# A change to a kernel

A Trainium2 kernel in raw Bass. Each change is traced through the code before it is run; then its result is given, and at the end why.

## The inputs

From the reference program:

~~~python
D_MODEL = 1024
BATCH = 1
SEQ = 256
DEPTH = 2
CTX_LEN = 256
GRID_W = 64
N_HEADS = 16
HEAD_DIM = D_MODEL // N_HEADS
D_FF = 2816
N_MIXERS = 2
NA_KH_MAX = 8
NA_KW = 16
NA_QC = 16
NA_KBW = 2 * NA_KW
CONV_W = 3
ROPE_BASE = 10000.0
N_MOD = 9
N_NA_LAYERS = (DEPTH + N_MIXERS - 1) // N_MIXERS
N_CONV_LAYERS = DEPTH // N_MIXERS
DN_ALPHA = (2.0 * DEPTH) ** 0.25
DN_BETA = (8.0 * DEPTH) ** -0.25
LN_EPS = 1e-6
N_META = 16
CHUNK = 128
PAD = CHUNK
ROPE_THETA = 10000.0
EPS = 1e-6
LB_FLOOR = 1e-30
RET_HEADS = 4
RET_DK = 128
RET_DV = 256
HG_HEADS = 8
HG_DK = 128
HG_DV = 128
DA_HEADS = 8
DA_DH = 64
DA_DV = 2 * DA_DH
N_BRANCH = 3
BRANCH_WIDTH = 1024
Q_BLOCK = 128
MASK_VALUE = -1e30
RET_QK_W = RET_HEADS * RET_DK
RET_V_W = RET_HEADS * RET_DV
HG_K_W = HG_HEADS * HG_DK
HG_V_W = HG_HEADS * HG_DV
DA_QK_W = DA_HEADS * 2 * DA_DH
DA_V_W = DA_HEADS * DA_DV
IN_WIDTH = sum(IN_SPLITS)
F32 = jnp.float32
_drawn_inputs = setup_inputs
def setup_inputs(seed=0):
    out = dict(first_inputs(seed))
    for name, value in second_inputs(seed + 1).items():
        if name != "x":
            out[name + "_2"] = value
    return out
def setup_inputs(seed=0):
    import zlib
    import numpy as np
    out = dict(_drawn_inputs(seed))
    spreads = {}
    factors = {'na_rpb': 26.951,
     'hg_lb_2': 13.119,
     'da_subln_g_2': 4.827,
     'norm_ffn_g_2': 2.842,
     'ffn_conv_b_2': 5.51,
     'norm_final_g_2': 8.114}
    for name, (base, spread) in spreads.items():
        noise = np.random.default_rng([zlib.crc32(name.encode()), seed]).standard_normal(out[name].shape)
        drawn = base * np.exp(spread * noise) if base else spread * noise
        out[name] = jnp.asarray(drawn.astype(out[name].dtype))
    for name, factor in factors.items():
        out[name] = (out[name] * factor).astype(out[name].dtype)
    return out
~~~

## The kernel

This version passes the check below. Parts that the changes do not touch are left out, as marked.

~~~python
from contextlib import ExitStack
import math
import numpy as np
import concourse.bass as bass
from concourse import mybir
F32 = mybir.dt.float32
F32R = mybir.dt.float32r
I32 = mybir.dt.int32
ALU = mybir.AluOpType
ACT = mybir.ActivationFunctionType
AX = mybir.AxisListType
P = 128
D = 1024
KT = D // P
F = 2816
FT = F // P
SEQ = 256
CTX = 256
N_META = 16
T1 = SEQ + CTX
T2 = N_META + SEQ
DEPTH = 2
PW = 512
UW = 256
NSLOT = 4
SHALLOW = ((0, 4), (4, 4))
DEEP = ((0, 4), (4, 4), (8, 4), (12, 4), (16, 3), (19, 3))
ADA = DEPTH * 9 * D // PW
# ... lines 29 to 35 stand in the diff
HH = 8
DH = 8
ALPHA = (2.0 * DEPTH) ** 0.25
EPS = 1e-6
IN_W = 13312
TURN = 4
# ... lines 42 to 44 left out
COLS = {}
_at = 0
for _name, _n in (("c", 2 * KT), ("ada_b", DEPTH * 9 * KT), ("ln_g", DEPTH * 3 * KT), ("ln_b", DEPTH * 3 * KT),
                  ("mix_g", DEPTH * KT), ("ffn_g", DEPTH * KT), ("final_g", KT), ("sc_w", 3 * KT),
                  ("conv_w", DEPTH * 3 * 2 * FT), ("conv_b", DEPTH * 2 * FT), ("hg_lb", DEPTH * KT),
                  ("subln", DEPTH), ("lam", DEPTH * 4)):
    COLS[_name] = _at
    _at += _n
NCOL = _at
# ... lines 54 to 90 left out
    for key, dim in (("_r", 128), ("_d", 64)):
# ... lines 92 to 116 left out
def gemm_steps(w):
    steps = []
    def add(name, units, src, layer=0, t0=0, T=SEQ, kch=SHALLOW, unroll=False):
        steps.append(dict(name=name, units=units, src=src, layer=layer, t0=t0, T=T, kch=kch, unroll=unroll))
    def plain(ap, col0=0):
        v = ap.rearrange("(k p) n -> p k n", p=P)
        def src(u, k0, nk):
# ... lines 124 to 127 left out
    def paired(ap, first, second):
        v = ap.rearrange("(k p) n -> p k n", p=P)
        def src(u, k0, nk):
# ... lines 131 to 155 left out
    for layer in range(DEPTH):
        w_in = w["w_in_2"][layer]
        for n, kinds in enumerate(((("store", 4, 0, 0), ("store", 4, 1024, 8), ("gate", 4, 2048, 16)),
# ... lines 159 to 161 left out
            for kind, units, at, tile in kinds:
# ... lines 163 to 168 left out
                steps[-1]["rope"] = {0: {1: (0, 1), 2: (2, 3), 3: (4, 5)}, 1024: {0: (6, 7)},
                                     7168: {u: (2 * u - 2, 2 * u - 1) for u in range(1, 8)}}.get(at, {})
                steps[-1]["values"] = {2048: 0, 6144: 1, 7168: 2}.get(at)
# ... lines 172 to 179 left out
        add("conv", FT, paired(w["w_ffn_in_2"][layer], 0, F), layer, t0=needed(layer), T=T2)
# ... lines 181 to 183 left out
    U, S = 0, 0
    for s in steps:
        s["U0"], s["S0"] = U, S
        U += s["units"]
# ... lines 188 to 199 stand in the diff
    ctx = ExitStack()
    with ctx:
        def sem(name):
            return ctx.enter_context(nc.semaphore(name))
        base = 16512
        arena = nc.sbuf_usable_end - 64
        class Region:
            def __init__(self, at):
                self.at = at
            def take(self, name, shape, dt=F32):
                off = (self.at + 31) // 32 * 32
                size = 4 * int(np.prod(shape[1:]))
                self.at = off + size
                assert self.at <= arena, (name, self.at, arena)
                return nc.alloc_sbuf_tensor_at(name, shape, dt, offset=off)
        R = Region(base)
        raw = R.take("raw", [P, NSLOT, 4, UW])
        high = R.take("high", [P, NSLOT, 4, UW], F32R)
        low = R.take("low", [P, NSLOT, 4, UW], F32R)
        x_at = R.at
        X = R.take("X", [P, KT, T1])
        cols = R.take("cols", [P, NCOL])
# ... lines 222 to 226 left out
        rs_at = (R.at + 31) // 32 * 32
        RS = R.take("RS", [P, 2, T1])
        epsc = R.take("epsc", [P, 2])
        dst = R.take("dst", [P, 4, 4])
        common_end = R.at
        A = Region(common_end)
        XX = A.take("XX", [P, 2, KT, T1], F32R)
        XH, XL = XX[:, 0, :, :], XX[:, 1, :, :]
        xl_at = A.at - 4 * KT * T1
        ACC = Region(xl_at).take("ACC", [P, T1])
        inner = A.at
        GG = A.take("GG", [P, 2, FT, T1], F32R)
        GH, GL = GG[:, 0, :, :], GG[:, 1, :, :]
        GU = Region(inner).take("GU", [P, 4, T1])
        A2 = Region(inner)
        TC = A2.take("TC", [P, KT, T1])
        TQ = A2.take("TQ", [P, KT, T1])
        E1 = Region(A.at)
        e1_at = (A.at + 31) // 32 * 32
        SG = E1.take("SG", [P, 2, T1])
# ... lines 247 to 263 stand in the diff
        NV = A4.take("NV", [P, 4, D])
        NVT = A4.take("NVT", [P, KT, T1])
        TBZ = A4.take("TBZ", [P, NH * 6 * GRID_W + CTX])
        TB = TBZ[:, 0:NH * 6 * GRID_W].rearrange("p (h j c) -> p h j c", j=6, c=GRID_W)
        NT = Region(A4.at - 4 * (NH * 6 * GRID_W + CTX) - 4 * KT * T1)
        SB = NT.take("SB", [P, 4, T1])
        PT = NT.take("PT", [P, 4, T1])
        SB2 = Region(e1_at).take("SB2", [P, 2, T1])
        nst = A4.take("nst", [P, 6, 4])
        A5 = Region(inner + 2 * 4 * FT * T1 // 2)
        UP = A5.take("UP", [P, KT, SEQ + 2])
        CV = A5.take("CV", [P, KT, SEQ])
        A5.at = max(A5.at, e1_end)
        con2 = Region(arena // 32 * 32 - 4 * NC2 - 32).take("con2", [P, NC2])
        B = Region(common_end)
        H = B.take("H", [P, KT, T2])
        NHh = B.take("NHh", [P, KT, T2], F32R)
        nhl_at = B.at
        NHl = B.take("NHl", [P, KT, T2], F32R)
        SQ = Region(nhl_at).take("SQ", [P, KT, T2])
        b_inner = B.at
        Y = B.take("Y", [P, KT, T2])
        oh_at = B.at
        OH = B.take("OH", [P, KT, T2], F32R)
# ... lines 288 to 291 left out
        MI = B.take("MI", [P, 24, T2])
        MJ = B.take("MJ", [P, 8, T2])
        MG = B.take("MG", [P, 8, T2])
        assert B.at <= arena - 4 * NC2 - 96
        QB = Region(oh_at).take("QB", [P, KT, T2])
        QB1 = Region(x_at).take("QB1", [P, KT, T2])
        DEC = Region(x_at).take("DEC", [P, 3 * RH, T2])
        GR1 = Region(x_at + 4 * KT * T2).take("GR1", [P, 6, T2])
        GR2 = Region(con1_at + 4 * P).take("GR2", [P, 2, T2])
        GR = Region(x_at).take("GR", [P, KT, T2])
        AM = Region(ol_at).take("AM", [P, KT, T2])
        B2 = Region(b_inner)
        G2H = B2.take("G2H", [P, FT, T2], F32R)
        G2L = B2.take("G2L", [P, FT, T2], F32R)
        CB = B2.take("CB", [P, 4, T2])
        SG2 = B2.take("SG2", [P, 4, T2])
        assert B2.at <= arena - 4 * NC2 - 96
        TN = Region(b_inner).take("TN", [P, KT, T2])
        PS = ctx.enter_context(nc.psum_tensor("PS", [P, 8, PW], F32))
# ... lines 311 to 315 left out
        s_raw = [sem(f"raw_slot{q}_loaded") for q in range(NSLOT)]
        s_part = [sem(f"ada_slot{q}_loaded") for q in range(len(parts_at))]
        s_raw0 = [sem(f"raw_first_panel{n}_loaded") for n in range(ADA_FIRST)]
        s_high = sem("high_chunks")
# ... lines 320 to 325 stand in the diff
        s_added = sem("high_products_added")
        s_gb = sem("conv_hidden_ready")
        s_hh = sem("hidden_high")
        s_hl = sem("hidden_low")
        s_adarow = sem("ada_row_ready")
# ... lines 331 to 333 left out
        s_adacols = sem("ada_columns_turned")
# ... lines 335 to 350 left out
        s_res = sem("residual_ready")
        s_chain = sem("dve_chain")
# ... lines 353 to 372 left out
        def ahead(s, i, p):
            nch = len(s["kch"])
            for c in range(nch):
                S = s["S0"] + 2 * nch * i + nch * p + c + NSLOT
                nk = s["kch"][c + NSLOT][1] if c + NSLOT < nch else 4
                yield S, slot_of(s, p, c), nk, not isinstance(S, int) or S < n_chunks
        def behind(eng, s, split, epilogue, second=None, between=None, after=None, ahead_of=None):
            def two(i, first=False):
                for p in range(2):
# ... lines 382 to 386 left out
                    if first and not p and between:
# ... lines 388 to 397 left out
            if not s.get("begun"):
# ... lines 399 to 405 left out
        def unit_of(S):
            s = next(s for s in reversed(steps) if s["S0"] <= S)
            return s["U0"] + (S - s["S0"]) // len(s["kch"])
        def previous(A):
            return next((B for B in range(A - 1, -1, -1) if part_slot[B] == part_slot[A]), None)
# ... lines 411 to 421 stand in the diff
        def flat(ap):
            return ap.rearrange("p a t -> p (a t)")
        def bc(ap, n):
            return bass.AP(ap.tensor, ap.offset, [ap.ap[0], [0, n], *ap.ap[1:]])
# ... lines 426 to 435 left out
        SUM_BANK, VAR_BANK, COL_BANK, ROW_BANK = 4, 5, 5, 6
        def bank(p, j, n=1):
            return PS[:, 2 * p + j:2 * p + j + n, :]
        def ones_pair(b, src, T, v):
            for k in (2 * v, 2 * v + 1):
                last = nc.tensor.matmul(PS[:, b, 0:T], ones[:], src[:, k, 0:T], start=(k == 0), stop=(k == KT - 1))
# ... lines 442 to 563 left out
        def tail_logs(act, layer, n, half):
# ... lines 565 to 572 left out
            src = PS[:, 2 + 2 * half:4 + 2 * half, :].rearrange("p b (h t) -> p (b h) t", h=2)
# ... lines 574 to 598 left out
        def values_pe(pe, s, n):
            t0, wd = CHUNKS[n]
            src = (MI[:, 8:16, :], MJ, MI[:, 16:24, :])[s["values"]]
# ... lines 602 to 615 left out
        def rope_pe(pe, s, tiles, freed):
            first = rope_first(s)
            rot = cc("rot_d" if s["at"] == 7168 else "rot_r", P)
            pe.wait_ge(s_free, freed)
            for u in tiles:
                if first + u >= 2:
                    pe.wait_ge(s_rope1, first + u - 1)
                nc.tensor.matmul(PS[:, 6 + u % 2, 0:T2], rot, MI[:, u, :], start=True, stop=True).then_inc(s_rot, 1)
        def rope_dve(dve, s, tiles):
            first = rope_first(s)
            sin = cc("sin_d" if s["at"] == 7168 else "sin_r")
            for u in tiles:
                dve.wait_ge(s_rot, first + u + 1)
                if u >= 2:
                    dve.wait_ge(s_rope2, first + u - 1)
                nc.vector.tensor_tensor(EX[:, u % 2, :], PS[:, 6 + u % 2, 0:T2], sin,
                                        ALU.mult).then_inc(s_rope1, 1)
            for u in tiles:
                dve.wait_ge(s_rope1, first + u + 1)
                dve.wait_ge(s_ropec, first + u + 1)
                nc.vector.tensor_tensor(MI[:, u, :], MI[:, u, :], EX[:, u % 2, :], ALU.add).then_inc(s_rope2, 1)
        def rope_pool(pool, s, n):
            first = rope_first(s)
            cos = cc("cos_d" if s["at"] == 7168 else "cos_r")
            for u in range(n):
                pool.wait_ge(s_rot, first + u + 1)
# ... lines 642 to 836 left out
        def da_act(act, layer, early_split, early_gate):
# ... lines 838 to 846 left out
            for t in range(DU + 7):
# ... lines 848 to 876 left out
                if t in DA_FILLS:
                    x = DA_FILLS.index(t)
                    if x % 2:
                        act.wait_ge(s_chunk, merge_step(layer, 2)["S0"] + x + 5)
# ... lines 881 to 1194 left out
        def hg_dve(dve, link, layer, early_split, early_gate):
# ... lines 1196 to 1210 left out
            def pick_level(n, c):
# ... lines 1212 to 1214 left out
                parts = [(c * P, P, PS[:, level_banks(n, c):level_banks(n, c) + 2, :])]
# ... lines 1216 to 1218 left out
                for t0, wd, src in parts:
                    src = src.rearrange("p a (h t) -> p (a h) t", t=wd)
# ... lines 1221 to 1297 left out
        def na_values_act(act, h):
            n, a = divmod(h, 2)
            act.wait_ge(s_nvt, h + 1)
            nc.scalar.copy(NV[:, n, a * PW:(a + 1) * PW], PS[:, SUM_BANK, :]).then_inc(s_nvc, 1)
# ... lines 1302 to 1319 left out
        def na_pe(pe, U_end):
# ... lines 1321 to 1325 left out
            for j in range(NU // 2 + 3):
                if j == 1:
                    pe.wait_ge(s_nvc, KT)
                    pe.wait_ge(s_mod, ADA // TURN)
# ... lines 1330 to 1459 left out
        def rms_act(act, m):
# ... lines 1461 to 1464 left out
            nc.scalar.activation(RS[:, 1, 0:T2], RS[:, 0, 0:T2], ACT.Exp, scale=-0.5).then_inc(s_rrd, 1)
# ... lines 1466 to 1469 left out
        def rms_dve(dve, m, name, layer):
# ... lines 1471 to 1476 left out
            for k in range(KT):
                out = s_rmod if m < 4 else s_modd_final
                nc.vector.scalar_tensor_tensor(TN[:, k, :], H[:, k, :], col(name, layer * KT + k),
                                               RS[:, 1, 0:T2], ALU.mult, ALU.mult).then_inc(out, 1)
# ... lines 1481 to 1486 left out
        def _(sp):
            def ada_src(n, c):
                layer, i = divmod(n, ADA // DEPTH)
                v = w["ada_w"][layer].rearrange("(k p) n -> p k n", p=P)
                return [v[:, 2 * c + x, PW * i:PW * i + PW] for x in range(2)]
            def load(dst, loaded, parts):
                for src, ks, ns in parts:
                    sp.dma_start(dst[:, ks, ns], src).then_inc(loaded, 16)
            def load_ada(dst, loaded, n, c):
                for x, src in enumerate(ada_src(n, c)):
                    d = dst[:, 2 * x:2 * x + 2, :].rearrange("p a n -> p (a n)")
                    sp.dma_start(d, src).then_inc(loaded, 16)
# ... lines 1499 to 1510 stand in the diff
                for c, (k0, nk) in enumerate(s["kch"]):
                    S, slot = S0 + c, slot_of(s, p, c)
                    if not isinstance(S, int) or S >= NSLOT:
                        sp.wait_ge(s_low, S + 1)
                    if not isinstance(S, int) or S:
                        load(raw[:, slot], s_raw[slot], s["src"](u, k0, nk))
                    for A in issued_after(S):
                        load_part(A)
            for n in (0, 2, 1, 3):
                if n == 1:
                    load(raw[:, 0], s_raw[0], steps[0]["src"](0, *SHALLOW[0]))
                for c in range(4):
                    load_ada(raw0[:, 4 * FIRST_PLACE[n] + c], s_raw0[n], n, c)
            for s in steps:
                nch = len(s["kch"])
                if rolled(s):
                    with sp.Fori(0, s["units"] // 2) as i:
                        for p in range(2):
                            load_unit(s, 2 * i + p, p, s["S0"] + nch * (2 * i + p))
                else:
                    for u in range(s["units"]):
                        load_unit(s, u, u % 2, s["S0"] + nch * u)
            sp.wait_ge(s_modd_final, KT)
            sp.dma_start(out_d, TN[:, :, N_META:T2]).then_inc(s_out, 16)
            sp.wait_ge(s_out, 16)
        @block.tensor
        def _(pe):
            for _ in range(4):
                pe.sem_inc(s_chunk, 1)
            norms = rmss = 0
            def ada_part(n, c):
                t, x = divmod(n, TURN)
                if n < ADA_FIRST:
                    src = raw0[:, 4 * FIRST_PLACE[n] + c]
                    if c == 0:
                        pe.wait_ge(s_raw0[n], 128)
                    rows, first, final = ROW_BANK + n % 2, n < 2, n >= 2
                else:
                    A = 4 * (n - ADA_FIRST) + c
                    src = parts_at[part_slot[A]]
                    pe.wait_ge(s_part[part_slot[A]], 32 * part_slot[:A + 1].count(part_slot[A]))
                    if x == 0 and c == 0:
                        pe.wait_ge(s_adarow, max(1, t - 1))
                    rows, first, final = ROW_BANK + t % 2, x == 0, x == TURN - 1
                for y in range(2):
                    k = 2 * c + y
                    h, g = divmod(k, 4)
                    last = nc.tensor.matmul(PS[32 * g:32 * g + 32, rows, :],
                                            SCW[:, k, SC0 - 2 * x:SC0 - 2 * x + 32],
# ... lines 1560 to 1565 stand in the diff
                    pe.wait_ge(s_mod, t)
                else:
                    pe.wait_ge(s_mod0, 1)
                if pairs_done[0]:
                    pe.wait_ge(s_nr1, pairs_done[0])
                turns_done[0] = t + 1
                ada_fold().then_inc(s_adacols, 1)
            def ada_fold():
                for j in range(4):
                    last = nc.tensor.matmul(PS[:, COL_BANK, 2 * TURN * j:2 * TURN * (j + 1)],
                                            adarow[:, j * P:(j + 1) * P], con1[:, C1["fold"]:C1["fold"] + 2 * TURN],
# ... lines 1577 to 1579 left out
            for n in (0, 2, 1, 3):
# ... lines 1581 to 1584 left out
                for c in range(4):
                    ada_part(n, c)
            def early_chunk(s, x):
                u, c = divmod(x, 2)
                S, b = s["S0"] + x, early_bank(s["n"], u)
                pe.wait_ge(s_low, S + 5)
# ... lines 1591 to 1602 left out
                last.then_inc(s_chunk, 1)
            def early_piece(s, i):
# ... lines 1605 to 1607 left out
                pe.wait_ge(s_low, s["S0"] + x + 5)
# ... lines 1609 to 1617 left out
                if j:
                    last.then_inc(s_chunk, 1)
                elif c:
                    last.then_inc(s_filled, 1)
            for n_step, s in enumerate(steps):
# ... lines 1623 to 1635 left out
                def rows_ready(u, c, k_end):
# ... lines 1637 to 1640 left out
                    if len(s["kch"]) > 2:
                        pe.wait_ge(s_hl, s["hid0"] + 2 - FT + k_end)
                    if name == "add" and len(s["kch"]) == 2:
                        pe.wait_ge(s_yl, 2 * s["layer"] + c + 1)
                    if name == "res" and s["r"] == 1 and s["layer"]:
                        pe.wait_ge(s_hl, s["hid0"] + 2 * c)
                def gemm_unit(u, p, S, slot0):
                    kch = s["kch"]
                    for c, (k0, nk) in enumerate(kch):
                        pe.wait_ge(s_low, S + c + 5)
# ... lines 1651 to 1655 left out
                        slot = (slot0 + c) % NSLOT
                        for j in range(2):
                            if isinstance(S, int) and S + c == 0 and j == 1:
                                ada_columns(0)
                            out = bank(p, j)[:, :, t0:T].rearrange("p a n -> p (a n)")
                            for k in range(nk):
                                if name in ("glu", "v", "cgate") and (rolled(s) or not u) and j == 0:
                                    pe.wait_ge(s_xl, KT * norms + k0 + k + 1)
                                if s.get("after_rms") and (rolled(s) or not u) and j == 0 and k % 2 == 0:
                                    pe.wait_ge(s_rxl, 4 * (rmss - 1) + (k0 + k) // 2 + 1)
                                wh = high[:, slot, k, j * P:(j + 1) * P]
                                wl = low[:, slot, k, j * P:(j + 1) * P]
                                xh, xl = mh[:, k0 + k, t0:T], ml[:, k0 + k, t0:T]
                                begin, end = k0 + k == 0, c == len(kch) - 1 and k == nk - 1
                                if wide(s, u):
                                    two = bank(p, j).rearrange("p a (x n) -> p (a x) n", x=2)
                                    both = (XX if mh is XH else GG)[:, :, k0 + k, 0:T]
# ... lines 1673 to 1677 left out
                                        last = nc.tensor.matmul(two, wh, both, start=False, stop=end)
                                    continue
                                nc.tensor.matmul(out, wh, xh, start=begin, stop=False)
                                nc.tensor.matmul(out, wh, xl, start=False, stop=False)
# ... lines 1682 to 1688 stand in the diff
                            na_values_pe(pe, s["halves"][u])
                def sum_pair(v):
                    pe.wait_ge(s_acc, 5 * (norms + 1))
                    nc.tensor.matmul(PS[:, SUM_BANK, 0:T], ones[:], row_acc(T), start=True, stop=False)
# ... lines 1693 to 1695 left out
                if rolled(s):
                    with pe.Fori(0, s["units"] // 2) as i:
                        for p in range(2):
                            gemm_unit(2 * i + p, p, s["S0"] + nch * (2 * i + p), slot_of(s, p, 0))
                else:
                    if s.get("norm") and norms == 0:
                        pe.wait_ge(s_ones, 1)
                    for u in range(s.get("begun", 0), s["units"]):
                        gemm_unit(u, u % 2, s["S0"] + nch * u, slot_of(s, u % 2, 0))
                        if s["U0"] + u - 1 in turn_unit:
                            ada_columns(turn_unit.index(s["U0"] + u - 1))
                        if s.get("at") == 9216 and u == 1:
                            lambda_pe(pe, s["layer"])
                        if s.get("at") == 7168 and u == 0:
                            pe.wait_ge(s_lame, s["layer"] + 1)
                        if s.get("values") is not None and u < 3:
# ... lines 1712 to 1714 left out
                if s.get("norm"):
                    sum_pair(3).then_inc(s_sum, 1)
                    keep_busy(pe, 3)
                    if norms == 0:
                        pe.wait_ge(s_mod, sum(U is None or U + 1 < U_end for U in turn_unit))
# ... lines 1720 to 1759 left out
        def _(act):
            norms = rmss = 0
            def split_high(S, slot, nk):
                act.wait_ge(s_raw[slot], 8 * (S - slot) + 32)
                act.wait_ge(s_chunk, S + 1)
                nc.scalar.copy(high[:, slot, 0:nk, :], raw[:, slot, 0:nk, :]).then_inc(s_high, 1)
# ... lines 1766 to 1778 left out
            def residual_rows(m, T):
                for k in range(KT):
# ... lines 1781 to 1783 left out
                    nc.scalar.activation(dst, TC[:, k, 0:T], ACT.Identity, bias=sm("xb")[:, k:k + 1],
                                         scale=sm("xg")[:, k:k + 1]).then_inc(s_res, 1)
# ... lines 1786 to 1790 left out
            nc.scalar.activation(scf[:, 0:2 * KT], cin, ACT.Sigmoid).then_inc(s_silu, 1)
# ... lines 1792 to 1799 left out
            def early_sigmoid(u, s):
# ... lines 1801 to 1811 left out
                act.wait_ge(s_chunk, s["S0"] + 2 * u + 6)
                nc.scalar.activation(merge_room(s["n"], u), PS[:, b:b + 2, 0:T2], ACT.Sigmoid).then_inc(s_act, 1)
            def early_logits(s):
                b = early_bank(1, 0)
                act.wait_ge(s_chunk, s["S0"] + 6)
                nc.scalar.copy(merge_room(1, 0), PS[:, b:b + 2, 0:T2]).then_inc(s_logits, 1)
            for n_step, s in enumerate(steps):
                name, T = s["name"], s["T"]
                def epilogue(u, p):
                    U = s["U0"] + u
                    done = s["S0"] + len(s["kch"]) * (u + 1) + 4
                    if name == "glu" and wide(s, u):
                        act.wait_ge(s_chunk, done)
                        ps = bank(p, 0, 2).rearrange("p a (x n) -> p a x n", x=2)
                        nc.scalar.copy(gate_sums(p), ps[:, :, 1, :]).then_inc(s_act, 1)
                    elif name == "glu":
                        act.wait_ge(s_hl, s["hid0"] + u + 1)
                        act.wait_ge(s_chunk, done)
                        nc.scalar.activation(SG[:, p:p + 1, 0:T], bank(p, 0)[:, :, 0:T],
                                             ACT.Sigmoid).then_inc(s_act, 1)
                    elif name == "cgate":
                        act.wait_ge(s_chunk, done)
                        act.wait_ge(s_free, U + 1)
                        nc.scalar.copy(SG[:, p:p + 1, 0:T], bank(p, 0)[:, :, 0:T]).then_inc(s_act, 1)
                    elif name in ("gate", "mgate"):
                        act.wait_ge(s_chunk, done)
# ... lines 1838 to 1840 left out
                    elif name == "forget":
                        act.wait_ge(s_chunk, done)
# ... lines 1843 to 1846 left out
                    elif name == "conv":
                        if not isinstance(u, int) or u:
                            conv_high(u - 1, 1 - p)
                        act.wait_ge(s_chunk, done)
# ... lines 1851 to 1859 left out
                def second(u, p):
                    U = s["U0"] + u
                    if name == "glu":
                        act.wait_ge(s_free, U + 3)
                        if wide(s, u):
                            act.wait_ge(s_hl, s["hid0"] + u + 1)
# ... lines 1866 to 1868 left out
                        nc.scalar.copy(GH[:, bass.ds(u, 1), 0:T], SG[:, p:p + 1, 0:T]).then_inc(s_hh, 1)
                    elif name == "bgate":
                        act.wait_ge(s_free, U + 3)
                        nc.scalar.copy(GH[:, bass.ds(2 * u, 2), 0:T],
                                       SG[:, p, :].rearrange("p (a t) -> p a t", a=2)).then_inc(s_hh, 1)
# ... lines 1874 to 1879 left out
                if name == "cgate":
                    act.wait_ge(s_hl, s["hid0"] + 2)
# ... lines 1882 to 1909 left out
                if s.get("norm"):
# ... lines 1911 to 1919 left out
                    nc.scalar.activation(RS[:, 1, 0:T], RS[:, 0, 0:T], ACT.Exp, scale=-0.5).then_inc(s_rdev, 1)
# ... lines 1921 to 1929 left out
                    if norms == 6:
                        act.wait_ge(s_res, 6 * KT + KT)
# ... lines 1932 to 1954 left out
        def _(dve):
            chain = [0]
            def link(ins):
                chain[0] += 1
                ins.then_inc(s_chain, 1)
                dve.wait_ge(s_chain, chain[0])
            norms = rmss = 0
            for _ in range(4):
                dve.sem_inc(s_low, 1)
            for _ in range(2):
                dve.sem_inc(s_free, 1)
            def split_low(S, slot, nk):
# ... lines 1967 to 1972 stand in the diff
                return [mod[:, c, at + x * KT:at + (x + 1) * KT] for x in range(3)]
            def columns(m):
                layer, r = divmod(m, 3)
                ng = layer * 3 + r - 1
# ... lines 1977 to 1982 left out
            def norm_vectors(m):
                if m < 5:
                    dve.wait_ge(s_mod, (6 * (m + 1) + 3) // TURN + 1)
                    columns(m + 1)
                al = ALPHA if m < 5 else 1.0
# ... lines 1988 to 1994 stand in the diff
                for k in range(4 * hf, 4 * hf + 4):
                    for c in range(T // SEQ):
                        t = slice(c * SEQ, (c + 1) * SEQ)
                        last = nc.vector.tensor_scalar(TQ[:, k, t], src[:, k, t], sm("ag", c)[:, k:k + 1],
# ... lines 1999 to 2005 left out
            def scaled(k, T):
                for c in range(T // SEQ):
                    t = slice(c * SEQ, (c + 1) * SEQ)
                    last = nc.vector.scalar_tensor_tensor(TQ[:, k, t], TC[:, k, t], sm("ag", c)[:, k:k + 1],
                                                          RS[:, 1, t], ALU.mult, ALU.mult)
# ... lines 2011 to 2018 left out
            def first_columns(hf):
                k = slice(4 * hf, 4 * hf + 4)
                for c in range(2):
                    shift, scale, _ = vectors(0, c)
                    nc.vector.tensor_scalar(sm("ag", c)[:, k], scale[:, k], 1.0, None, ALU.add)
# ... lines 2024 to 2030 stand in the diff
            def ada_turns(U):
                if U in turn_unit:
                    ada_rows(turn_unit.index(U))
                if U - 1 in turn_unit:
                    ada_modulation(turn_unit.index(U - 1))
            def ada_modulation(t):
                dve.wait_ge(s_adacols, t + 1)
                ada_biased(t, slice(0 if t else 1, TURN, 1 if t else 2)).then_inc(s_mod, 1)
            def ada_biased(t, panels):
                parts = PS[:, COL_BANK, 0:8 * TURN].rearrange("p (j x c) -> p c x j", j=4, c=2)
                at = slice(4 * TURN * t, 4 * TURN * (t + 1))
                bias = col("ada_b", 4 * TURN * t, 4 * TURN).rearrange("p (x j) -> p x j", j=4)
                for c in range(2):
                    dst = mod[:, c, at].rearrange("p (x j) -> p x j", j=4)
                    last = nc.vector.tensor_tensor(dst[:, panels], parts[:, c, panels], bias[:, panels], ALU.add)
# ... lines 2046 to 2048 left out
            nc.vector.memset(SCW[:], 0.0).then_inc(s_sc4, 1)
            dve.wait_ge(s_silu, 1)
            dve.wait_ge(s_sc4, 1)
            cin = cols[:, COLS["c"]:COLS["c"] + 2 * KT].rearrange("p (c k) -> p c k", c=2)
# ... lines 2053 to 2058 stand in the diff
            ada_biased(0, slice(0, TURN, 2)).then_inc(s_mod0, 1)
            dve.wait_ge(s_mod0, 1)
            first_columns(0)
            dve.wait_ge(s_tokens, 48)
            modulated(0, X, T1)
            split_low(0, 0, 4)
            x_low(0, 0, T1)
# ... lines 2066 to 2070 left out
            modulated(1, X, T1)
            x_low(0, 1, T1)
            for S in range(2, NSLOT):
                split_low(S, S, 4)
            def early_low(x, s):
                split_low(s["S0"] + NSLOT + x, x, 4)
# ... lines 2077 to 2083 left out
            for n_step, s in enumerate(steps):
# ... lines 2085 to 2087 left out
                def epilogue(u, p):
                    U = s["U0"] + u
# ... lines 2090 to 2096 left out
                    elif name == "res":
                        dve.wait_ge(s_chunk, done)
                        if u == 0:
                            dve.wait_ge(s_res, KT * (norms + 1))
# ... lines 2101 to 2116 left out
                    elif name in ("q", "k", "v"):
                        dve.wait_ge(s_chunk, done)
# ... lines 2119 to 2124 left out
                    elif name == "cgate":
# ... lines 2126 to 2130 left out
                        for tap in range(3):
                            w_tap = col("sc_w", tap * KT + u)
                            x = UP[:, f, tap:tap + SEQ]
                            if tap == 0:
                                ins = nc.vector.tensor_scalar(CV[:, f, :], x, w_tap, None, ALU.mult)
                            else:
                                ins = nc.vector.scalar_tensor_tensor(CV[:, f, :], x, w_tap, CV[:, f, :],
                                                                     ALU.mult, ALU.add)
                            ins.then_inc(s_mid, 1)
                            dve.wait_ge(s_mid, s["mid0"] + 3 * u + tap + 1)
                    elif name == "bgate":
                        dve.wait_ge(s_chunk, done)
                        dve.wait_ge(s_hl, s["hid0"] + u + 1)
# ... lines 2144 to 2146 left out
                    elif name == "store":
                        dve.wait_ge(s_chunk, done)
# ... lines 2149 to 2161 left out
                    elif name == "branch":
                        dve.wait_ge(s_chunk, done)
# ... lines 2164 to 2171 left out
                    elif name == "add":
                        dve.wait_ge(s_chunk, done)
# ... lines 2174 to 2176 left out
                    elif name == "conv":
                        for j in range(2):
# ... lines 2179 to 2181 left out
                            for tap in (1, 0):
                                sh = 2 - tap
                                c = CB[:, 2 * p + j:2 * p + j + 1, sh:T2]
                                ins = nc.vector.scalar_tensor_tensor(
                                    c, ps[:, :, 0:T2 - sh], col("conv_w", (3 * s["layer"] + tap) * 2 * FT + ft), c,
                                    ALU.mult, ALU.add)
                                if tap == 1:
                                    ins.then_inc(s_mid, 1)
                                    dve.wait_ge(s_mid, s["mid0"] + 4 * u + (1, 3)[j])
                                else:
                                    ins.then_inc(s_mid if j == 0 else s_free, 1)
                def second(u, p):
# ... lines 2194 to 2199 left out
                    elif name == "conv":
# ... lines 2201 to 2204 left out
                        dve.wait_ge(s_hl, s["hid0"] + u + 1)
# ... lines 2206 to 2246 left out
                if s.get("norm"):
# ... lines 2248 to 2257 left out
                    if m < 5:
                        dve.wait_ge(s_mod, (6 * (m + 1) + 5) // TURN + 1)
# ... lines 2260 to 2297 left out
        def _(pool):
            pool.sem_inc(s_hl, 1)
            pool.sem_inc(s_hl, 1)
            pool.dma_start(cols[:], cols_d).then_inc(s_tokens, 16)
# ... lines 2302 to 2306 left out
            for k in range(KT):
                nc.gpsimd.tensor_scalar(X[:, k, :], X[:, k, :], ALPHA, None, ALU.mult).then_inc(s_res, 1)
            pool.dma_start(rpb_skew, bass.AP(rpb_d.tensor, 0, [[0, GRID_W], [RPB_W, NH * 7], [1, RPB_W]])
                           ).then_inc(s_skew_out, 16)
            def hidden_low(s, u, p):
# ... lines 2312 to 2323 left out
                nc.gpsimd.tensor_tensor(out, x, h.bitcast(F32), ALU.subtract).then_inc(s_hl, 1)
            def add_rows(s, n):
                acc = row_acc(s["T"])
                for k in range(1, 6):
# ... lines 2328 to 2331 left out
                    before = X[:, 0, 0:s["T"]] if k == 1 else acc
                    nc.gpsimd.tensor_tensor(acc, before, X[:, k, 0:s["T"]], ALU.add).then_inc(s_acc, 1)
# ... lines 2334 to 2341 left out
            for s in steps:
# ... lines 2343 to 2357 left out
                if s["name"] == "res" and s["layer"] == 0 and s["r"] == 0:
# ... lines 2359 to 2361 left out
                    for j in range(6):
                        pool.wait_ge(s_free, U_end + 3 + j // 2)
                        for rp in range(2):
                            src = bass.AP(rpb_skew.tensor, (1 - rp + j) * RPB_W + GRID_W - 1,
                                          [[NH * 7 * RPB_W - 1, GRID_W], [7 * RPB_W, NH], [1, GRID_W]])
                            pool.dma_start(TB[64 * rp:64 * rp + 64, :, j, :], src).then_inc(s_bias, 16)
# ... lines 2368 to 2383 left out
def kernel(**inputs):
# ... lines 2385 to 2393 left out
    cols = np.concatenate([
# ... lines 2395 to 2413 left out
~~~

## The check

Each version is built for the chip and then run in the instruction-level simulator with its race detector on. The run must end, and the outputs must be finite and agree with the reference within bounds. A version can fail by a data race, a semaphore race, a deadlock, NaN or inf, wrong values, a read of memory that it has not written, or a refusal by the build. The simulator fills memory that was never written with NaN and refuses most reads of bytes that still belong to an earlier tile.

## Change 1, to the kernel above

~~~diff
--- before.py
+++ after.py
@@ -29,7 +29,9 @@
 ADA_FIRST = 4
 FIRST_PLACE = (0, 2, 1, 3)
 ADA_PARTS = 4 * (ADA - ADA_FIRST)
-ADA_HOSTS = ((0, 32, 80), (44, 24, 24), (68, 16, 24))
+ADA_HOSTS = ((2, 16, 32, 4), (18, 11, 16, 1), (30, 11, 16, 1), (46, 9, 16, 1), (56, 9, 16, 1), (66, 9, 16, 1),
+             (76, 8, 16, 2))
+ON_DVE = range(3, 8)
 NH, HD = 16, 64
 GRID_W, GRID_H = 64, SEQ // 64
 RH = 4
@@ -188,12 +190,14 @@
         S += s["units"] * len(s["kch"])
     return steps, S
 def part_hosts():
-    return [S0 + x * n // parts for S0, n, parts in ADA_HOSTS for x in range(parts)]
+    return [S0 + x // group * group * n // parts for S0, n, parts, group in ADA_HOSTS for x in range(parts)]
 HOST = part_hosts()
 def ada_parts(S):
     return [A for A in range(ADA_PARTS) if HOST[A] == S] if isinstance(S, int) else ()
+def turn_of(A):
+    return 1 + A // (4 * TURN)
 def turn_host(t):
-    return HOST[4 * TURN * t - 1]
+    return HOST[4 * TURN * t - 1] + (2 if t in ON_DVE else 0)
 RPB_W = 128
 def two_block_kernel(nc, w, tokens, meta, cols_d, const1_d, const2_d, rpb_d, rpb_skew, out_d):
     steps, n_chunks = gemm_steps(w)
@@ -247,17 +251,31 @@
         SC0 = 2 * (TURN - 1)
         SCW = E1.take("SCW", [P, KT, SC0 + 32])
         adarow = E1.take("adarow", [P, T1])[:]
+        acc2 = E1.take("acc2", [P, PW])[:]
+        ONEW = E1.take("ONEW", [P, 2 * TURN + 31])
+        silu = E1.take("silu", [P, 2 * KT])
         e1_end = E1.at
         A3 = Region(inner)
         raw0 = A3.take("raw0", [P, 4 * ADA_FIRST, 4, UW])
         scf = A3.take("scf", [P, 4 * 2 * KT])
         parts_at = [Region(at).take(f"part{q}", [P, 4, UW]) for q, at in enumerate(
-            [inner + 4 * T1 * f for f in (16, 18, 20, FT + 16, FT + 18, FT + 20)]
-            + [inner + 4 * T1 * 2 * FT - 4 * 4 * UW])]
-        parts_at += [Region(e1_at).take("part_sg", [P, 4, UW]), Region(rs_at).take("part_rs", [P, 4, UW])]
-        TAIL, PSG, PRS = 6, 7, 8
-        part_slot = [A % 6 if A < 80 else (PSG, PRS)[A % 2] if A < 104 else (PSG, TAIL)[A % 2]
-                     for A in range(ADA_PARTS)]
+            [inner + 4 * T1 * f for f in (FT + 20, FT + 18, FT + 16, 20, 18, 16)]
+            + [common_end + 4 * T1 * f for f in (0, 2, 4, 6, KT + 1, KT + 3, KT + 5)]
+            + [inner + 4 * T1 * (2 * FT - 2), inner, inner + 4 * T1 * 2])]
+        acc3 = Region(common_end + 4 * T1 * (2 * KT - 1)).take("acc3", [P, PW])[:]
+        ROWS, TAIL, TOP = range(6, 13), 13, (14, 15)
+        def part_room(S):
+            if S < 44:
+                return range(6) if S < 32 else (0, 1, 3, 4) if S < 36 else (0, 3)
+            return ROWS if S < 68 else (TAIL, *TOP)
+        part_slot = []
+        for A in range(ADA_PARTS):
+            used = {q: B for B, q in enumerate(part_slot)}
+            part_slot.append(min(part_room(HOST[A]), key=lambda q: used.get(q, -1)))
+        def ada_acc(t, x):
+            if x == 3:
+                return acc3 if t in (5, 6) else adarow
+            return acc2 if x == 2 else (RS if t < 5 else SG)[:, x, :]
         A4 = Region(inner)
         NQ = A4.take("NQ", [P, KT, SEQ])
         NK = A4.take("NK", [P, KT, T1])
@@ -320,6 +338,8 @@
         s_low = sem("low_chunks")
         s_chunk = sem("chunks_multiplied")
         s_ada = sem("ada_parts_multiplied")
+        s_adak = sem("ada_parts_accumulated")
+        s_adasum = sem("ada_panels_summed")
         s_free = sem("units_evacuated")
         s_act = sem("act_epilogue")
         s_mid = sem("dve_epilogue_steps")
@@ -411,11 +431,15 @@
         issue = []
         for A in range(ADA_PARTS):
             before = previous(A)
-            due = HOST[before] + 4 if before is not None else {PSG: 47, PRS: 47, TAIL: 71}.get(part_slot[A], 1)
+            first = 3 + max(0, A - 1) if HOST[A] < 44 else 52 + (HOST[A] - 46) if HOST[A] < 68 else 75
+            due = HOST[before] + 8 if before is not None else first
             issue.append(max([due] + issue[-1:]))
-        assert all(at <= HOST[A] + 4 for A, at in enumerate(issue))
+        assert all(at <= HOST[A] + 8 for A, at in enumerate(issue))
         def issued_after(S):
             return [A for A in range(ADA_PARTS) if issue[A] == S] if isinstance(S, int) else ()
+        sum_after = {turn_host(t): t for t in ON_DVE}
+        def parts_done(A, dve):
+            return sum((turn_of(B) in ON_DVE) == dve for B in range(A + 1)) + (0 if dve else 4 * ADA_FIRST)
         turn_unit = [None] + [unit_of(turn_host(t)) for t in range(1, ADA // TURN)]
         def col(name, n=0, w=1):
             return cols[:, bass.ds(COLS[name] + n, w)]
@@ -1499,12 +1523,17 @@
             def load_part(A):
                 slot, before = part_slot[A], previous(A)
                 if before is not None:
-                    sp.wait_ge(s_ada, 4 * ADA_FIRST + before + 1)
-                elif slot == PSG:
-                    sp.wait_ge(s_hl, FT + 2)
+                    if turn_of(before) in ON_DVE:
+                        sp.wait_ge(s_adak, parts_done(before, True))
+                    else:
+                        sp.wait_ge(s_ada, parts_done(before, False))
+                elif slot in ROWS:
+                    sp.wait_ge(s_chunk, steps[1]["S0"] + 4)
                 elif slot == TAIL:
                     sp.wait_ge(s_chunk, steps[2]["S0"] + 4)
-                elif slot < 3:
+                elif slot in TOP:
+                    sp.wait_ge(s_res, KT + 4)
+                elif slot > 2:
                     sp.wait_ge(s_ada, 4 * ADA_FIRST)
                 load_ada(parts_at[slot], s_part[slot], ADA_FIRST + A // 4, A % 4)
             def load_unit(s, u, p, S0):
@@ -1560,6 +1589,14 @@
                                             src[:, 2 * y:2 * y + 2, :].rearrange("p a n -> p (a n)"),
                                             start=(first and h == 0), stop=(final and h == 1))
                 last.then_inc(s_ada, 1)
+            def ada_sum(t):
+                pe.wait_ge(s_adak, parts_done(4 * TURN * t - 1, True))
+                pe.wait_ge(s_adarow, t - 1)
+                for x in range(TURN):
+                    last = nc.tensor.matmul(PS[32 * x:32 * x + 32, ROW_BANK + t % 2, :],
+                                            ONEW[:, 2 * (TURN - x) - 1:2 * (TURN - x) + 31], ada_acc(t, x),
+                                            start=True, stop=True)
+                last.then_inc(s_adasum, 1)
             def ada_columns(t):
                 pe.wait_ge(s_adarow, t + 1)
                 if t:
@@ -1682,7 +1719,10 @@
                                 last = nc.tensor.matmul(out, wl, xh, start=False, stop=end)
                         last.then_inc(s_chunk, 1)
                         for A in ada_parts(S + c):
-                            ada_part(ADA_FIRST + A // 4, A % 4)
+                            if turn_of(A) not in ON_DVE:
+                                ada_part(ADA_FIRST + A // 4, A % 4)
+                        if isinstance(S, int) and S + c in sum_after:
+                            ada_sum(sum_after[S + c])
                         if not rolled(s) and c == 0 and u in s.get("pairs", ()):
                             na_rope_pe(pe, s["pairs"][u])
                         if not rolled(s) and c == 1 and u in s.get("halves", ()):
@@ -1967,6 +2007,30 @@
                 dve.wait_ge(s_high, S + 1)
                 nc.vector.tensor_tensor(low[:, slot, 0:nk, :], raw[:, slot, 0:nk, :],
                                         high[:, slot, 0:nk, :].bitcast(F32), ALU.subtract).then_inc(s_low, 1)
+                for A in ada_parts(S - NSLOT if isinstance(S, int) else S):
+                    if turn_of(A) in ON_DVE:
+                        ada_accumulate(A)
+            def ada_accumulate(A):
+                t, x, c = turn_of(A), A // 4 % TURN, A % 4
+                slot = part_slot[A]
+                dve.wait_ge(s_part[slot], 32 * part_slot[:A + 1].count(slot))
+                if x == 0 and c == 0 and t - 1 in ON_DVE:
+                    dve.wait_ge(s_adasum, t - ON_DVE[0])
+                if x == 0 and c == 0 and t == 5:
+                    dve.wait_ge(s_hl, FT + 2)
+                if x == 3 and c == 0:
+                    dve.wait_ge(s_adacols, t if t not in (5, 6) else 1)
+                for y in range(2):
+                    k = 2 * c + y
+                    src, acc = flat(parts_at[slot][:, 2 * y:2 * y + 2, :]), ada_acc(t, x)
+                    if k == 0:
+                        ins = nc.vector.tensor_scalar(acc, src, silu[:, k:k + 1], None, ALU.mult)
+                    else:
+                        ins = nc.vector.scalar_tensor_tensor(acc, src, silu[:, k:k + 1], acc, ALU.mult, ALU.add)
+                    if y == 0:
+                        link(ins)
+                ins.then_inc(s_adak, 1)
+                dve.wait_ge(s_adak, parts_done(A, True))
             def vectors(m, c):
                 layer, r = divmod(m, 3)
                 at = 9 * KT * layer + 3 * r * KT
@@ -1988,7 +2052,7 @@
                 link(nc.vector.tensor_scalar(sm("xg"), col("ln_g", m * KT, KT), al, None, ALU.mult))
                 link(nc.vector.tensor_scalar(sm("xb"), col("ln_b", m * KT, KT), al, None, ALU.mult))
             def gates(m):
-                for c in range(2 if m < 2 else 1):
+                for c in range(2 if m < 1 else 1):
                     link(nc.vector.tensor_scalar(sm("gate", c), vectors(m, c)[2], 0.5 if m % 3 != 1 else 1.0, None,
                                                  ALU.mult))
             def modulated(hf, src, T):
@@ -2024,7 +2088,10 @@
                     last = nc.vector.tensor_copy(sm("ab", c)[:, k], shift[:, k])
                 link(last)
             def ada_rows(t):
-                dve.wait_ge(s_ada, 4 * TURN * (t + 1))
+                if t in ON_DVE:
+                    dve.wait_ge(s_adasum, t - ON_DVE[0] + 1)
+                else:
+                    dve.wait_ge(s_ada, parts_done(4 * TURN * t - 1, False))
                 if t:
                     dve.wait_ge(s_adacols, t)
                 nc.vector.tensor_copy(adarow, PS[:, ROW_BANK + (t % 2 if t else 1), :]).then_inc(s_adarow, 1)
@@ -2053,6 +2120,9 @@
             sig = scf[:, 0:2 * KT].rearrange("p (c k) -> p c k", c=2)
             for c in range(2):
                 nc.vector.tensor_tensor(SCW[:, :, SC0 + c], cin[:, c, :], sig[:, c, :], ALU.mult).then_inc(s_sc4, 1)
+            link(nc.vector.tensor_tensor(silu[:], cols[:, COLS["c"]:COLS["c"] + 2 * KT], scf[:, 0:2 * KT], ALU.mult))
+            link(nc.vector.memset(ONEW[:], 0.0))
+            link(nc.vector.memset(ONEW[:, 2 * TURN - 1:2 * TURN], 1.0))
             dve.wait_ge(s_ada, 2 * TURN)
             nc.vector.tensor_copy(adarow, PS[:, ROW_BANK, :]).then_inc(s_row0, 1)
             dve.wait_ge(s_col0, 1)
~~~

### Trace

1. Hunks in order.
 - `ADA_HOSTS` gets groups, and `ON_DVE` = turns 3..7.
 - `part_hosts`, `turn_of` and `turn_host` change, the last adding +2 for DVE turns.
 - `acc2`, `ONEW` and `silu` are added to E1. `parts_at` is rebuilt as 16 slots, and `acc3`, `part_room` and `ada_acc` are new.
 - Semaphores `s_adak` and `s_adasum` are added.
 - The issue schedule changes, and `sum_after` and `parts_done` appear.
 - SP's `load_part` has new waits.
 - PE gains `ada_sum` and skips DVE parts.
 - DVE's `split_low` runs `ada_accumulate`.
 - `gates` drops c=1 for m=1, `ada_rows` has new waits, and `silu`/`ONEW` are initialised.

2. Hosts by hand. There are 36 panels, so A runs 0..127 in turns 1..8.
 - Turn 1: hosts 2..8. Turn 2: 10..16. Turn 3: 18..28. Turn 4: 30..40. Turn 5: 46..54. Turn 6: 56..64. Turn 7: 66..74. Turn 8: 76..83.
 - The sum of parts is 32+5*16+16=128.
 - `turn_host` gives 8, 16, 30, 42, 56, 66, 76, 83.
 - With glu S 0..43 (22 units of 2) and the DEEP step S 44..67 (4 units of 6), units are 4, 8, 15, 21, 24, 25, then 30 and 33 if the next steps have four two-chunk units.

3. Arithmetic of the new sum. `ONEW` is 39 wide with its one at column 7.
 - Panel x takes columns 7-2x..38-2x, so the one lands at index 2x. x=0 ends at 39, inside the tensor.
 - The old stationary put condition c of panel x at index 2x+c, in quadrant g. The fold adds the four quadrants.
 - Now quadrant x alone holds row 2x and the rest are zero, so the fold gives the same c=0 value.
 - Row 2x+1 becomes zero, so condition 1 has only the bias from panel 12 on. Blocks m=0 and m=1 use panels 0..11, which are turns 0..2 and still on PE.
 - Does m=1 need the condition-1 gate? `NQ` is `[P, KT, SEQ]`, so only SEQ rows leave that mixer. The residual lines with T are partly left out, but the shapes agree.

4. `silu` is `cols["c"]` times the sigmoid in `scf`, layout (c k), so columns 0..7 are condition 0. Its writer follows `dve.wait_ge(s_silu, 1)` and is linked. `ONEW`'s memset and its one are linked too. PE reads it only after `s_adak`, which DVE increments later.

5. Same-engine chains. In `ada_accumulate` y=0 is linked, and y=1 increments `s_adak` and is waited for. The next part therefore reads a landed accumulator. The waits count exactly: A=32 gives 1, A=47 gives 16, A=111 gives 80.

6. Does a DVE part come too late for its slot's memory? The part with host H is read at split H+4.
 - Slots 2 and 5 (rows 16, 17) are allowed for S<32. Host 31 is read at split 35, unit 15; row 16 is written after unit 16's evacuation by `act.wait_ge(s_free, U + 3)`.
 - Slots 1 and 4 (rows 18, 19): host 35, split 39, unit 17.
 - Slots 0 and 3 (rows 20, 21): A=63, host 40, split 44, in unit 20. Row 20 is written after DVE's epilogue of unit 20, which needs chunk 41. The order inside `behind` is left out, but it is natural for the splits to precede the epilogue. That holds by one step only.

7. SP deadlock? A reused slot is issued at HOST[before]+8 at the earliest.
 - SP at S waits `s_low` S+1, meaning splits through S-4, at least HOST[before]+4, where DVE consumes it.
 - A=63 follows A=61 (host 38), so issue is 46 against a bound of 48. SP needs split 42 and A=61's accumulation; DVE needs A=63 at split 44. No cycle.
 - First uses: ROWS at host+6, and TAIL/TOP at 75 for host 68, bound 76.
 - Slots 0..2 lie at rows 38..43, clear of `raw0` (rows 0..31). Slots 3..5 overlap it and wait `s_ada` 16.

8. ROWS slots are XX rows 0..7 and 9..14, and `acc3` is row 15; `ACC` is row 8 and untouched.
 - Loads wait `s_chunk` 48, all glu chunks.
 - The last readers are host 67 at split 71, before the norm on DVE, so refilling XX comes after.
 - TAIL, at inner+86016, waits for chunk 67. A4 as printed ends near inner+83040.

9. TOP is inner..inner+8192, that is `TC` rows 0..3 and all of `NQ`.
 - The load waits `s_res` 12: 8 from Pool and four residual rows of norm 0. The residual reads a normalised `TC` row, so the scaling read has passed.
 - Who writes NQ? The q step. Hosts in TOP reach 83.
 - `name in ("glu", "v", "cgate")` shows v comes first. If k is second (NK starts exactly at inner+8192), q starts at 84 and its epilogue waits for a later chunk. The order of k and q is left out.

10. Accumulator reuse.
 - Turns 3 and 4 use RS, before norm 0. Turns 5..7 use SG, after `s_hl` FT+2; the old code kept parts in SG through S 83.
 - A new turn waits `s_adasum` for its predecessor: t=4 needs 1, t=7 needs 4.
 - `adarow` as x=3: t=3 waits `s_adacols` 3, t=4 waits 4, t=7 waits 7. The last comes from PE after unit 26; DVE needs it at split 76, unit 28.
 - `ada_rows` overwrites `adarow` only after `s_adasum`.

11. Row banks. `ada_sum(t)` waits `s_adarow` t-1, i.e. turn t-2 was copied from the same bank. Turn 8 on PE waits 7, turn 6 read. All four quadrants start fresh. `ada_rows(8)` waits 16+48=64, the total PE count.

12. Adjacent turn units 24 and 25 are new.
 - At U=25 DVE runs `ada_rows(6)`, needing `s_adacols` 6, which PE gives after unit 25. `columns(5)` needs rows(5) (U=24) and mod(4) (U=22).
 - Would splits 66 and 67 be behind it on DVE? `ada_modulation` at U already waited for PE to finish unit U in the old code, so `ada_turns` must follow that unit's splits. Then mod(5) precedes `columns(6)` by `s_mod` 6.
 - PE's norm wait counts None, 4, 8, 15, 21, 24 = 6, satisfied.

13. Space. E1 grows 2048+160+64=2272 bytes. The parts sum close to the arena end, but lines 222 to 226 and the size of `con2` are left out, so the total cannot be formed. `con2` sits at the top with no assertion against `e1_end`. This stays the main open risk, next to the semaphore count, up nine. Operands are legal: fp32 SBUF into the matmul, [P,1] scalars, 512 columns.

14. Weighing. No certain fault appears. The riskiest new access is the TOP slot over TC/NQ, closed by `sp.wait_ge(s_res, KT + 4)` together with k running before q. Next is A=63 on rows 20/21, closed by ACT's `s_free` wait. If it fails, a race in those places or a refusal for space is likeliest. The forecast is a pass.

Verdict before the run: it passes the check (chance of passing: 75 in 100).

### Result

The version passed the check.

## Why change 1 passed

A near version failed with a data race:

~~~text
RaceCondition: Single-core race (core 0)
WRITE(SG_67) without proper synchronization with prior op READ(SG_67) which is Pool instruction #38, but this WRITE is only synchronized with Pool instructions through #37.
Prior Instruction I-26384 :  PL TensorTensor wait:S[hidden_high]>=21 out=[dt.float32r@GG_63_set+21504:[[22528, 128], [1, 512]]] in=[dt.float32@SG_67_set:[[1024, 128], [1, 512]], dt.float32@GG_63_set+10240:[[22528, 128], [1, 512]]] op=AluOpType.subtract  update:S[hidden_low]++1
[cut]
~~~

From that version to this one:

~~~diff
--- before.py
+++ after.py
@@ -263,4 +263,5 @@
             + [common_end + 4 * T1 * f for f in (0, 2, 4, 6, KT + 1, KT + 3, KT + 5)]
             + [inner + 4 * T1 * (2 * FT - 2), inner, inner + 4 * T1 * 2])]
+        acc3 = Region(common_end + 4 * T1 * (2 * KT - 1)).take("acc3", [P, PW])[:]
         ROWS, TAIL, TOP = range(6, 13), 13, (14, 15)
         def part_room(S):
@@ -273,5 +274,7 @@
             part_slot.append(min(part_room(HOST[A]), key=lambda q: used.get(q, -1)))
         def ada_acc(t, x):
-            return (acc2, adarow)[x - 2] if x > 1 else (RS if t < 5 else SG)[:, x, :]
+            if x == 3:
+                return acc3 if t in (5, 6) else adarow
+            return acc2 if x == 2 else (RS if t < 5 else SG)[:, x, :]
         A4 = Region(inner)
         NQ = A4.take("NQ", [P, KT, SEQ])
@@ -2014,6 +2017,8 @@
                 if x == 0 and c == 0 and t - 1 in ON_DVE:
                     dve.wait_ge(s_adasum, t - ON_DVE[0])
+                if x == 0 and c == 0 and t == 5:
+                    dve.wait_ge(s_hl, FT + 2)
                 if x == 3 and c == 0:
-                    dve.wait_ge(s_adacols, t)
+                    dve.wait_ge(s_adacols, t if t not in (5, 6) else 1)
                 for y in range(2):
                     k = 2 * c + y
~~~

The change moves the x=0 accumulator of turn 5 into `SG[:, 0, :]`. Its first write is A=64 (host 46, DVE split 50). The last glu units have used the same bytes: ACT fills them and Pool subtracts from them to make the hidden low part.

The line that keeps this right is `dve.wait_ge(s_hl, FT + 2)`. `s_hl` starts at 2 and the glu step has 22 units, so 24 means that every Pool subtract is complete.

The near version lacks that line. Its message names Pool #38 with output `GG_63_set+21504`, which is 42 rows of 512, so row 20 of `GL`. Its input is `SG_67_set` at offset 0 and its wait is `hidden_high>=21`: unit 20, half 0. DVE was ordered only through #37. The writing instruction is cut off; it is likely the first `tensor_scalar` of A=64, whose accumulator is half 0. `s_part`, `s_adasum` and the link waits of that part do not cover Pool's read.

The rule comes from the message. The skill pages agree that engines are ordered only through semaphores. The `acc3` hunks move only x=3 and do not touch this pair; what they alone change was not run.

On a chip. No chip run of this version is shown, and a pass in the simulator leaves that open.

The trace in hindsight. Step 10 decided it, in one clause: turns 5..7 use SG "after `s_hl` FT+2". It did not count that wait out, and step 14 ranked TOP and A=63 as riskier.

Step 10, "the old code kept parts in SG through S 83": false. The old PSG slot took even A, the last A=126 with host 68 + 22*16//24 = 82; host 83 belonged to TAIL.

Step 3, "condition 1 has only the bias from panel 12 on": false for the last turn. `ON_DVE` is turns 3..7, which are panels 12..31; turn 8 (panels 32..35) stays on PE with `SCW` and still forms both conditions. The step's conclusion about blocks m=0 and m=1 does not depend on this.

Steps 6, 9 and 12 rested partly on left-out lines: the order inside `behind`, the k/q order with the residual rows, and where `ada_turns` stands. The pass settles those doubts for the simulator, and also step 13's space and semaphore count and step 3's dropped condition-1 gate.

To carry over. When an accumulator moves to another engine and into a buffer an earlier step used, find that buffer's last reader on each engine, and count the semaphore value that covers its final unit before the first new write.
